# A change to a kernel

A Trainium2 kernel in raw Bass. Each change is traced through the code before it is run; then its result is given, and at the end why.

## The inputs

From the reference program:

~~~python
D_MODEL = 1024
BATCH = 1
SEQ = 256
DEPTH = 2
GRID_W = 64
CTX_LEN = 256
HEAD_DIM = 64
ATTN_SCALE = HEAD_DIM ** -0.5
BLOCK = 128
N_MIX_HEADS = D_MODEL // HEAD_DIM
A_HEADS = N_MIX_HEADS // 2
A_KV_HEADS = A_HEADS // 4
A_WINDOW = 128
B_HEADS = N_MIX_HEADS - A_HEADS
NA_KH_MAX = 8
NA_KW = 16
NA_QCOLS = 16
NA_KCOLS = 32
C_HEADS = D_MODEL // (2 * HEAD_DIM)
C_VDIM = 2 * HEAD_DIM
ROPE_THETA = 10000.0
ROPE_AXIS_DIM = HEAD_DIM // 2
FF_DIM = 256 * math.ceil(8 * D_MODEL / (3 * 256))
N_EXPERTS = 8
TOP_K = 2
EXPERT_FF = 7 * D_MODEL // 2
LN_EPS = 1e-5
N_EVEN = (DEPTH + 1) // 2
N_ODD = DEPTH // 2
DN_ALPHA = (2 * DEPTH) ** 0.25
DN_BETA = (8 * DEPTH) ** -0.25
MASK_VALUE = -1e30
A_Q = A_HEADS * HEAD_DIM
A_KV = A_KV_HEADS * HEAD_DIM
B_W = B_HEADS * HEAD_DIM
AB_SPLITS = [A_Q, A_Q + A_KV, A_Q + 2 * A_KV, A_Q + 2 * A_KV + B_W, A_Q + 2 * A_KV + 2 * B_W]
AB_IN = A_Q + 2 * A_KV + 3 * B_W
AB_OUT = A_Q + B_W
C_QK = C_HEADS * 2 * HEAD_DIM
~~~

The reference program's inputs, by name, type and shape:

~~~text
x: float32 [1, 256, 1024]
c: float32 [1, 1024]
ctx: float32 [1, 256, 1024]
c_ctx: float32 [1024]
w_mod: float32 [2, 1024, 6144]
b_mod: float32 [2, 6144]
ln_g: float32 [2, 2, 1024]
ln_b: float32 [2, 2, 1024]
w_in_ab: float32 [1, 1024, 2304]
w_out_ab: float32 [1, 1024, 1024]
sink_a: float32 [1, 8]
rpb_b: float32 [1, 8, 15, 31]
w_in_c: float32 [1, 1024, 3072]
w_out_c: float32 [1, 1024, 1024]
lam_c: float32 [1, 4, 64]
subln_c: float32 [1, 128]
w_ffn_up: float32 [1, 1024, 5632]
w_ffn_down: float32 [1, 2816, 1024]
w_router: float32 [1, 1024, 8]
w_exp_up: float32 [1, 8, 1024, 7168]
w_exp_down: float32 [1, 8, 3584, 1024]
~~~

## The kernel

This version passes the check below. Parts that the changes do not touch are left out, as marked.

~~~python
import math
from contextlib import ExitStack
import numpy as np
import concourse.bass as bass
from concourse import mybir
F32 = mybir.dt.float32
F32R = mybir.dt.float32r
U32 = mybir.dt.uint32
I32 = mybir.dt.int32
ALU = mybir.AluOpType
ACT = mybir.ActivationFunctionType
AX = mybir.AxisListType
P = 128
D = 1024
KT = D // P
# ... lines 16 to 54 left out
NS = 3
BIG = 2 * P
SLOTS = BIG + NS * LANE
# ... lines 58 to 63 left out
M_FIRST = M_SLOT + NS * NI
# ... lines 65 to 96 left out
def item_constants():
# ... lines 98 to 114 left out
    cm[:, M_3N:M_3N + NE] = NS * n[:NE]
# ... lines 116 to 118 left out
    for j in range(NS):
        cm[:, M_SLOT + j * NI:M_SLOT + (j + 1) * NI] = NS * n + j
    return cm
def trunk(nc, x, ctx_in, vecs, consts, item_consts, w_mod, ln_g, ln_b, w_in_ab, w_out_ab, sink_a, rpb, w_in_c,
          w_out_c, lam_c, subln, w_up, w_down, w_router, w_eup, w_edown, out):
    ctx = ExitStack()
    with ctx:
# ... lines 126 to 161 left out
        S = sb("S", [P, 2, 4, 512], F32, R0 + 58 * K)
# ... lines 163 to 174 left out
        GATE = sb("GATE", [P, 2, D], F32, R0 + 64 * K)
# ... lines 176 to 179 left out
        NST = EFT // 4
        up_order = [(0, 0), (0, 1), ("big", 0), (0, 2), (0, 3), (1, 0), ("big", 1), (1, 1),
                    (1, 2), (1, 3), ("big", 2), (2, 0), (2, 1), (2, 2), ("big", 3), (2, 3)]
        UPI = NS * NST
# ... lines 184 to 209 left out
        FS = sb("FS", [P, KT, NS * LANE], F32, 0)
# ... lines 211 to 224 left out
        YG = sb("YG", [P, 4, 512], F32, 0)
# ... lines 226 to 229 left out
        GS = sb("GS", [P, NS, EFT, LANE], F32, R0 + 40 * K)
        o = R0 + 40 * K + 4 * NS * EFT * LANE
# ... lines 232 to 234 left out
        SSIL = sb("SSIL", [P, NS, P], F32, o); o += 4 * NS * P
# ... lines 236 to 244 left out
        YS = sb("YS", [P, NS, 512], F32, o)
        YSH = sb("YSH", [P, NS, 512], F32R, o); o += 6144
# ... lines 247 to 277 left out
        CHOICE = SR[0:NC, 320:320 + (NS + 1) * NI]
# ... lines 279 to 281 left out
        PS = ctx.enter_context(nc.psum_tensor("PS", [P, 8, 512], F32))
# ... lines 283 to 315 left out
        for st in range(FT // 2):
# ... lines 317 to 461 left out
        s_gev = sem("gathered_modulated")
# ... lines 463 to 484 left out
        s_yg = sem("expert_out_gated")
        s_back01 = sem("back_made_zero_or_one")
        s_yh = sem("gated_out_hi_ready")
        s_ylo = sem("weighted_out_lo_ready")
# ... lines 489 to 625 left out
        def unit_at(st, j, i):
            if isinstance(i, int) and st < 2:
                return ((0, 0), (1, 0), (0, 1), (0, 2), (1, 1), (1, 2)).index((st, j))
            return NS * st + j
        def sum_bank(n):
            return 5 - n % 2
        def small_used(who, what, st, h, i):
            if isinstance(i, int):
                return s_sused, i * SPI + (SPI + small_at1.index(order1.index((who, what, st, h))) + 1)
            return s_sused, i * SPI + (SPI + small_at.index(order.index((who, what, st, h))) + 1)
# ... lines 636 to 756 left out
        def _(pe):
# ... lines 758 to 765 left out
            def mod_columns(u):
                pe.wait_ge(s_modrow, u + 1)
                bank, at = column_place(u)
                for h in range(2):
                    last = nc.tensor.transpose(PS[:, bank, at + h * P:at + (h + 1) * P], mod_row(u)[:, h, :], ident)
                last.then_inc(s_modcol, 1)
            def mod_chunk(m):
                u, q = divmod(m, MQ)
                bank, at = mod_place(u)
# ... lines 775 to 778 left out
                for k in range(2):
                    for j in range(4):
                        last = mm(PS[j * LANE:(j + 1) * LANE, bank, at:at + 256], ST[:, 2 * q + k, :], w[:, k, j, :],
# ... lines 782 to 839 left out
            def h_halves():
                for n, b in enumerate(ln_blocks(0)):
# ... lines 842 to 847 left out
                    for dt in range(KT):
                        bank, at = half_place(1, turn, dt)
                        last = nc.tensor.transpose(PS[:, bank, at + j * P:at + (j + 1) * P],
# ... lines 851 to 853 left out
            def turn_latents(n):
# ... lines 855 to 859 left out
                for dt in range(KT):
                    bank, at = half_place(2, 0, dt)
                    last = nc.tensor.transpose(PS[:, bank, at + n * P:at + (n + 1) * P],
# ... lines 863 to 865 left out
            def turn_context(part):
# ... lines 867 to 871 left out
                for dt in range(4 * part, 4 * part + 4):
                    bank, at = half_place(2, 1, dt)
                    for j in range(2):
                        last = nc.tensor.transpose(PS[:, bank, at + j * P:at + (j + 1) * P],
# ... lines 876 to 1178 left out
            def router():
# ... lines 1180 to 1210 left out
                mm(PS[0:1, 4, 0:NI], CM[0:NC, M_E:M_E + 1], CHOICE[:, NS * NI:], start=True, stop=True).then_inc(s_bte, 1)
# ... lines 1212 to 1214 left out
                n = (NS + 1) * NI
                mm(PS[0:1, 3, 32:32 + n], CM[0:NC, M_C:M_C + 1], CHOICE, start=True, stop=True)
                mm(PS[0:1, 3, 72:72 + NS * NI], CM[0:NC, M_E:M_E + 1], CHOICE[:, 0:NS * NI], start=True,
                   stop=True).then_inc(s_tb, 1)
            def gather_small(dt):
                for b in range(2):
                    last = mm(PS[:, 7 if dt < 4 else 6, dt % 4 * NS * LANE:(dt % 4 + 1) * NS * LANE],
                              X[:, 2 + b, dt * P:(dt + 1) * P], SEL[:, b, BIG:SLOTS], start=(b == 0), stop=(b == 1))
                if dt % 4 == 3:
                    last.then_inc(s_gsm, 1)
            def gather_big(dt):
                for b in range(2):
                    last = mm(PS[:, dt // 2, dt % 2 * BIG:(dt % 2 + 1) * BIG], X[:, 2 + b, dt * P:(dt + 1) * P],
                              SEL[:, b, 0:BIG], start=(b == 0), stop=(b == 1))
                if dt % 2 == 1:
                    last.then_inc(s_gat, 2)
            def gather(i, dt):
                if dt >= 2:
                    pe.wait_ge(s_gev, i * KT + (dt - 1))
                for b in range(2):
                    last = mm(PS[:, 7 if dt % 2 == 0 else 1, 0:SLOTS], X[:, 2 + b, dt * P:(dt + 1) * P],
                              SEL[:, b, 0:SLOTS], start=(b == 0), stop=(b == 1))
                last.then_inc(s_gat, 1)
            def scatter_split(bank, b, n, start, last_half=False):
                hi = YAH[:, n, :] if n < 2 else YSH[:, n - 2, :]
                lo = YLB[:, n, :] if last_half else YLO[:, n, :] if n < 4 else YLX[:, :]
                at = BACKR[:, n, b * P:(b + 1) * P]
                mm(PS[:, bank, :], at, hi, start=start, stop=False)
                return mm(PS[:, bank, :], at, lo, start=False, stop=(n == 1 + NS))
            def scatter_half(b, bank, last_half):
                for n in range(2 + NS):
                    last = scatter_split(bank, b, n, n == 0, last_half)
                last.then_inc(s_sc2, 1)
            def scatter_last(sources):
                for bank, b in ((7, 0), (1, 1)):
                    for n in sources:
                        if n == 1 + NS:
                            mm(PS[:, bank, :], BACKR[:, n, b * P:(b + 1) * P].bitcast(F32), YS[:, n - 2, :], start=False,
# ... lines 1253 to 1259 stand in the diff
                pe.wait_ge(s_ln, ln_before[3])
                pe.wait_ge(s_gate, 12)
                for dt in range(KT):
                    gather_small(dt)
                def phases(i):
                    first = isinstance(i, int)
                    def big_up(st, kq):
                        a = 4 * st + kq
                        if st == 0 and kq % 2 == 0:
                            pe.wait_ge(s_he, i * 2 + (kq // 2 + 1))
                        pe.wait_ge(s_blo, i * BPI + (BPI + a + 1))
                        wh = BH[:, a % 2, :].rearrange("p (k g n) -> p k g n", k=2, g=2)
                        wl = expert_low(big_place(a, i)).rearrange("p (k g n) -> p k g n", k=2, g=2)
                        for g in range(2):
                            if kq == 0 and st >= 1:
                                pe.wait_ge(s_bmul if g else s_bsil, i * (2 * NST) + 2 * st)
                            if kq == 0 and st == 0 and g:
                                if first:
                                    pe.wait_ge(s_gev, KT)
                                    pe.wait_ge(s_fev, KT // 2)
                                else:
                                    pe.wait_ge(s_ylo, i * 10 - 1)
                            for k in range(2):
                                kt = kq * 2 + k
                                for s in range(2):
                                    sl = slice(s * P, (s + 1) * P)
                                    last = mm3(PS[:, 2 * g + s, :], HE[:, kt, sl], LE[:, kt, sl],
                                               wh[:, k, g, :], wl[:, k, g, :], kt == 0, kt == KT - 1)
                        last.then_inc(s_bused, 1)
                    def small_up(st, j, kq):
                        n = unit_at(st, j, i)
                        q = (order1 if first else order).index((j, "u", st, kq))
                        if kq == 0:
                            if n >= 2:
                                pe.wait_ge(s_sev, i * UPI + (n - 1))
                            elif not first:
                                pe.wait_ge(s_ylo, i * 10 - 3)
                        if n == 0:
                            if first:
                                pe.wait_ge(s_gfs, kq // 2 + 1)
                            else:
                                pe.wait_ge(s_gev, i * KT + (2 * kq + 2))
                        pe.wait_ge(*expert_landed(q, i))
                        w = expert_raw(q).rearrange("p (k a n) -> p k a n", k=2, a=4)
                        for k in range(2):
                            kt = 2 * kq + k
                            for a in range(4):
                                last = mm(PS[a * LANE:(a + 1) * LANE, sum_bank(n), 0:256],
                                          FS[:, kt, j * LANE:(j + 1) * LANE], w[:, k, a, :],
# ... lines 1309 to 1318 left out
                    def big_turn(st, s):
# ... lines 1320 to 1325 left out
                        elif not first:
# ... lines 1327 to 1342 left out
                    def big_down(nh, st):
                        n = nh * NST + st
                        a = 4 * NST + n
                        pe.wait_ge(s_tl, i * (2 * NST) + (n + 1))
                        if n == 0:
                            pe.wait_ge(s_bsil, i * (2 * NST) + 2 * NST)
                        pe.wait_ge(s_blo, i * BPI + (BPI + a + 1))
                        wh, wl = kview("m", BH[:, a % 2, :]), kview("m", expert_low(big_place(a, i)))
                        for k in range(4):
                            for s in range(2):
                                sl = slice(s * P, (s + 1) * P)
                                last = mm3(PS[:, 2 * nh + s, :], TH[:, n % 2, k, sl], TL[:, n % 2, k, sl],
                                           wh[:, k, :], wl[:, k, :], st == 0 and k == 0, st == NST - 1 and k == 3)
                        last.then_inc(s_bused, 1)
                    def small_down(nh, st, j, more):
                        q = order.index((j, "d", st, nh))
                        if nh == 0:
                            pe.wait_ge(s_smul, i * UPI + (NS * st + j + 1))
                            if st == 0 and j < 2:
                                pe.wait_ge(s_sev, i * UPI + (UPI - 1 + j))
                            if st == 0 and j == 2:
                                pe.wait_ge(s_bga, i * (2 * NST) + 2 * NST - 1)
                        elif st == 0:
                            pe.wait_ge(s_ylo, i * 10 + (1, 2, 5)[j])
                        pe.wait_ge(*expert_landed(q, i))
                        w = kview("m", expert_raw(q))
                        for k in range(4):
                            last = mm(PS[k * LANE:(k + 1) * LANE, 4 + j, :], GS[:, j, st * 4 + k, :], w[:, k, :],
                                      start=(st == 0), stop=(st == NST - 1))
                        last.then_inc(s_sused, 1)
                    def up_head():
                        for kq in range(4):
                            small_up(0, 0, kq)
                        pe.wait_ge(s_selb, 1)
                        for dt in range(4):
                            gather_big(dt)
                        small_up(1, 0, 0)
# ... lines 1380 to 1389 stand in the diff
                        small_up(0, 1, 1)
                        big_up(0, 2)
                        small_up(0, 1, 2)
                        small_up(0, 1, 3)
                        small_up(0, 2, 0)
                        small_turn(2)
                        big_up(0, 3)
                        small_up(0, 2, 1)
                        small_up(0, 2, 2)
                        big_up(1, 0)
                        small_up(0, 2, 3)
                        big_turn(0, 0)
                        small_up(1, 1, 0)
                        small_turn(3)
                        big_turn(0, 1)
                        big_up(1, 1)
                        small_up(1, 1, 1)
                        back_turn(0)
                        small_up(1, 1, 2)
                        small_up(1, 1, 3)
                        big_up(1, 2)
                        small_up(1, 2, 0)
                        small_turn(4)
                        back_turn(1)
                        small_up(1, 2, 1)
                        big_up(1, 3)
                        small_up(1, 2, 2)
                        small_up(1, 2, 3)
                    def up():
                        if first:
                            up_head()
                        for st in range(2 if first else 0, NST):
                            n = NS * st
                            small_up(st, 0, 0)
                            small_up(st, 0, 1)
                            if st >= 1:
                                small_turn(n - 1)
                            big_up(st, 0)
                            small_up(st, 0, 2)
                            if st == 0 and not first:
                                pe.wait_ge(s_ylo, i * 10)
# ... lines 1431 to 1438 left out
                            big_up(st, 1)
                            small_up(st, 1, 1)
                            if st == 0 and not first:
# ... lines 1442 to 1449 left out
                            big_up(st, 2)
# ... lines 1451 to 1456 left out
                            big_up(st, 3)
                            small_up(st, 2, 3)
                    def down(more):
                        for st in range(NST):
                            small_down(0, st, 0, more)
                            small_down(0, st, 1, more)
                            if st == 0:
                                small_turn(UPI - 1)
                            big_down(0, st)
                            if st == 0:
                                big_turn(NST - 1, 0)
                                big_turn(NST - 1, 1)
                            small_down(0, st, 2, more)
                        for st in range(NST):
                            small_down(1, st, 0, more)
                            small_down(1, st, 1, more)
                            big_down(1, st)
                            if st < WITH2:
                                small_down(1, st, 2, more)
                            if st == 1:
                                pe.wait_ge(s_back01, i + 1)
                                pe.wait_ge(s_ylo, i * 10 + 5)
                                scatter_half(0, 7, False)
                            if st == 2:
                                scatter_half(1, 0, False)
                            if more and st in GATHERS:
                                if st == min(GATHERS):
                                    pe.wait_ge(s_sel, i + 2)
                                    pe.wait_ge(s_selb, i + 2)
                                    pe.wait_ge(s_myd, i * 4 + 2)
                                for dt in GATHERS[st]:
                                    gather(i + 1, dt)
                        for st in range(WITH2, NST):
                            small_down(1, st, 2, more)
                            if more:
                                for dt in TRAILING[st]:
# ... lines 1493 to 1504 stand in the diff
                last_i = last_load(pe)
                phases(0)[0]()
                with pe.Fori(0, last_i) as i:
                    phases(i)[1](True)
                    phases(i + 1)[0]()
                phases(last_i)[1](False)
            project(0)
            attention0()
            project_out(0)
            h_halves()
            ffn()
            project(1)
            attention1()
            project_out(1)
            h_router()
            router()
            experts()
        @block.scalar
        def _(act):
            fn = nc.scalar.activation
            done = [0]
            def split(upto):
                for c in range(done[0], min(upto, C_MOE)):
                    act.wait_ge(*landed("weight", c))
                    if c >= 2:
                        act.wait_ge(*used[c - 2])
                    fn(WH[:, c % 2, 0:width(c)], raw("weight", c)[:, 0:width(c)], ACT.Copy).then_inc(s_hi, 1)
                    done[0] = c + 1
            act.wait_ge(s_vtc, 1)
            for s in range(2):
                fn(ST[:, :, s], VT[:, 96 + 8 * s:104 + 8 * s], ACT.Silu).then_inc(s_silu, 1)
            def mod_row_out(u):
                bank, at = mod_place(u)
                act.wait_ge(s_modused, MQ * u + MQ)
                fn(mod_row(u), PS[:, bank, at:at + 256].rearrange("p (h q) -> p h q", h=2), ACT.Copy)\
                    .then_inc(s_modrow, 1)
# ... lines 1541 to 1699 left out
            def modulate(h, turn, dts):
                l, seg = h // 2, 3 * (h % 2)
                half, toks = half_tokens(h, turn)
                for dt in dts:
                    act.wait_ge(s_hps, h_before[h] + turn * KT + min(dt // 2 * 2 + 2, KT))
                    bank, at = half_place(h, turn, dt)
                    fn(F[:, dt, toks], PS[:, bank, at:at + CTX], ACT.Identity,
# ... lines 1707 to 1773 left out
                if i + 2 < len(units):
                    product_hi(i + 2)
                if i in (2, 4):
                    mod_row_out(MOD_PRE + MOD_ATT + i // 2 - 1)
                if i == DU + 3:
                    mod_row_out(MOD_LAST)
            root_table()
            norm_latents()
            mixer(1)
            h_router()
            act.wait_ge(s_lp, 1)
            fn(LSUM[:, :], PS[:, 4, 0:SEQ], ACT.Copy).then_inc(s_ll, 1)
            act.wait_ge(s_gx, 1)
            fn(EXD, DIF, ACT.Exp).then_inc(s_ge, 1)
            gates(3)
            act.wait_ge(*used[C_MOE - 1])
            def gathered(i, dt):
                act.wait_ge(s_gat, i * KT + (dt + 1))
                ps = PS[:, 7 if dt % 2 == 0 else 1, 0:SLOTS]
                shift, scale = MODC[:, 1, 24 + dt, 0:1], MODC[:, 1, 32 + dt, 0:1]
                fn(FE[:, dt, :], ps[:, 0:BIG], ACT.Identity, bias=shift, scale=scale)
                fn(FS[:, dt, :], ps[:, BIG:SLOTS], ACT.Identity, bias=shift, scale=scale).then_inc(s_gev, 1)
            def gathered_hi(i, kh):
                if not isinstance(i, int):
                    act.wait_ge(s_bused, i * BPI + (kh - 1))
                act.wait_ge(s_gev, i * KT + 4 * (kh + 1))
                half = slice(4 * kh, 4 * kh + 4)
                fn(HE[:, half, :], FE[:, half, :], ACT.Copy).then_inc(s_heh, 1)
            def out_hi(j, nh, i):
                if nh == 0:
                    act.wait_ge(s_back01, i + 1)
                if j == "big":
                    act.wait_ge(s_bused, i * BPI + (4 * NST + (nh + 1) * NST))
                    for s in range(2):
                        fn(YAH[:, s, :], PS[:, 2 * nh + s, :], ACT.Identity, bias=SM[:, 373:374],
                           scale=SLOTW(s)).then_inc(s_y, 1)
                else:
# ... lines 1811 to 1817 stand in the diff
            for dt in range(KT):
                act.wait_ge(s_gsm, dt // 4 + 1)
                last = fn(FS[:, dt, :], PS[:, 7 if dt < 4 else 6, dt % 4 * NS * LANE:(dt % 4 + 1) * NS * LANE],
                          ACT.Identity, bias=MODC[:, 1, 24 + dt, 0:1], scale=MODC[:, 1, 32 + dt, 0:1])
                if dt % 4 == 3:
                    last.then_inc(s_gfs, 1)
            act.wait_ge(*expert_landed(big_at1[0], 0))
            fn(BH[:, 0, :], expert_raw(big_at1[0]), ACT.Copy).then_inc(s_bhi, 1)
            for kh in range(2):
                for dt in (4 * kh, 4 * kh + 1):
                    act.wait_ge(s_gat, 4 * kh + 2)
                    fn(FE[:, dt, :], PS[:, dt // 2, dt % 2 * BIG:(dt % 2 + 1) * BIG], ACT.Identity,
                       bias=MODC[:, 1, 24 + dt, 0:1], scale=MODC[:, 1, 32 + dt, 0:1]).then_inc(s_gev, 2)
                act.wait_ge(s_fev, 2 * kh + 2)
                gathered_hi(0, kh)
            last_i = last_load(act)
            def phases(i):
                def big_hi(a):
                    act.wait_ge(*expert_landed(big_place(a, i), i))
                    if a >= 2 or not isinstance(i, int):
                        act.wait_ge(s_bused, i * BPI + (a - 1))
                    fn(BH[:, a % 2, :], expert_raw(big_place(a, i)), ACT.Copy).then_inc(s_bhi, 1)
                def big_silu(st):
                    act.wait_ge(s_bused, i * BPI + (4 * st + 4))
                    if st >= 1:
                        act.wait_ge(s_bmul, i * (2 * NST) + 2 * st)
                    for s in range(2):
                        fn(MT[:, s, :], PS[:, s, :], ACT.Silu).then_inc(s_bsil, 1)
                def big_copy(st, s):
                    act.wait_ge(s_btp, i * (2 * NST) + (2 * st + s + 1))
                    fn(GA[:, 4 * st:4 * st + 4, s * P:(s + 1) * P],
                       PS[:, big_turn_bank(st, s), :].rearrange("p (k q) -> p k q", k=4), ACT.Copy).then_inc(s_bga, 1)
                def big_product_hi(n):
                    st = n % NST
                    act.wait_ge(s_bused, i * BPI + (4 * NST + max(n - 1, 0)))
                    if n < NST:
                        act.wait_ge(s_bga, i * (2 * NST) + (2 * st + 2))
                    fn(TH[:, n % 2, :, :], GA[:, 4 * st:4 * st + 4, :], ACT.Copy).then_inc(s_th, 1)
                def small_copy(st, j):
                    n = unit_at(st, j, i)
                    act.wait_ge(*small_used(j, "u", st, 3, i))
# ... lines 1859 to 1906 left out
                        small_copy(st, 0)
                        if st >= 1:
                            big_copy(st - 1, 1)
                        big_hi(4 * st + 2)
                        small_silu(st, 0)
                        big_hi(4 * st + 3)
                        if st == 1:
                            back_copy(0)
                        if st == 2:
                            back_copy(2)
                        small_copy(st, 1)
                        big_hi(4 * st + 4)
                        small_silu(st, 1)
                        if st == 1:
                            back_copy(1)
                        big_silu(st)
                        small_copy(st, 2)
                    big_product_hi(0)
                def down(more):
                    for nh in range(2):
                        for st in range(NST):
                            n = nh * NST + st
                            if (nh, st) == (1, 0):
                                for j in (0, 1, "big", 2):
                                    out_hi(j, 0, i)
                            if n + 1 < 2 * NST:
                                big_hi(4 * NST + n + 1)
                            if n == 0:
                                small_silu(NST - 1, 2)
                                big_copy(NST - 1, 0)
                                big_copy(NST - 1, 1)
                            if n + 1 < 2 * NST:
                                big_product_hi(n + 1)
                            if more and nh == 1 and st in GATHERS and st < NST - 1:
                                if st == min(GATHERS):
                                    act.wait_ge(s_sc2, i * 4 + 2)
# ... lines 1943 to 1949 stand in the diff
                    out_hi(0, 1, i)
                    out_hi(1, 1, i)
# ... lines 1952 to 1961 stand in the diff
            phases(0)[0]()
            with act.Fori(0, last_i) as i:
                phases(i)[1](True)
                phases(i + 1)[0]()
            phases(last_i)[1](False)
            for n in range(2):
                act.wait_ge(s_var, 11 + n)
                fn(SQ[:, n:n + 1], SV[:, n:n + 1], ACT.Sqrt).then_inc(s_std, 1)
        @block.vector
        def _(dve):
            v = nc.vector
            done = [0]
            chain = [0]
            term = [0]
            chain_sem = [s_dve]
            def link(ins):
                ins.then_inc(chain_sem[0], 1)
                chain[0] += 1
                dve.wait_ge(chain_sem[0], term[0] + chain[0])
            def split(upto):
                for c in range(done[0], min(upto, C_MOE)):
                    dve.wait_ge(s_hi, c + 1)
                    n = width(c)
                    v.tensor_tensor(WL[:, c % 2, 0:n], raw("weight", c)[:, 0:n], WH[:, c % 2, 0:n].bitcast(F32),
                                    ALU.subtract).then_inc(s_lo, 1)
                    done[0] = c + 1
            dve.wait_ge(s_vt, 1)
            v.tensor_copy(VT[:, :], PS[:, 7, 0:160]).then_inc(s_vtc, 1)
            dve.wait_ge(s_vtc, 1)
            for l in range(DEPTH):
                for seg in (1, 4):
                    at = VT[:, l * 48 + seg * 8:l * 48 + seg * 8 + 8]
                    link(v.tensor_scalar(at, at, 1.0, None, ALU.add))
            def mod_columns(u):
                dve.wait_ge(s_modcol, u + 1)
                bank, at = column_place(u)
                ps = PS[:, bank, at:at + 256].rearrange("p (h j q) -> p h j q", h=2, j=4)[:, :, :, 0:2]
# ... lines 1999 to 2222 left out
            def residual_block(p, nh, b, between=None):
# ... lines 2224 to 2231 left out
                gate = GATE3[:, half] if p == 3 else GATE[:, b // 2, half]
                tmp = TMP3 if p == 3 else TMP
                link(v.tensor_tensor(tmp[:, :], y, gate, ALU.mult))
# ... lines 2235 to 2396 left out
            v.tensor_scalar(CHOICE[:, NS * NI:], CM[0:NC, M_NI:M_NI + NI], RANK, CM[0:NC, M_T0:M_T0 + 1],
# ... lines 2398 to 2410 left out
            v.tensor_copy(TAB[:, TE + NS * NI:TE + (NS + 1) * NI], PS[0:1, 4, 0:NI]).then_inc(s_tabb, 1)
# ... lines 2412 to 2416 left out
            v.tensor_scalar(CHOICE[:, 0:NS * NI], CM[0:NC, M_SLOT:M_SLOT + NS * NI], IDXC, PRES,
# ... lines 2418 to 2420 left out
            n = (NS + 1) * NI
            v.tensor_scalar(TAB[:, TC:TC + n], PS[0:1, 3, 32:32 + n], float(NC), None, ALU.add)
            v.tensor_copy(TAB[:, TE:TE + NS * NI], PS[0:1, 3, 72:72 + NS * NI]).then_inc(s_tab, 1)
# ... lines 2424 to 2426 left out
            def select(i, ready=None):
# ... lines 2428 to 2430 left out
                for b in range(2):
                    for j in range(NS):
# ... lines 2433 to 2440 left out
            def select_weighted(i):
                c, e = slot_loads(i, TC, NC), slot_loads(i, TE, NE - 1)
                dve.wait_ge(s_gat, i * KT + KT)
                for b in range(2):
                    v.tensor_scalar(SEL[:, b, 0:BIG], CM[:, M_IOTA:M_IOTA + BIG], POS[:, b, bass.ds(c[3], 1)],
                                    GW[:, b, bass.ds(e[3], 1)], ALU.is_equal, ALU.mult)
                    for j in range(NS):
                        last = v.tensor_scalar(SEL[:, b, BIG + j * P:BIG + (j + 1) * P], CM[:, M_I32:M_I32 + P],
                                               POS[:, b, bass.ds(c[j], 1)], GW[:, b, bass.ds(e[j], 1)],
                                               ALU.is_equal, ALU.mult)
                last.then_inc(s_selg, 1)
            def gathered_lo(i, kh):
                dve.wait_ge(s_heh, i * 2 + (kh + 1))
                half = slice(4 * kh, 4 * kh + 4)
                v.tensor_tensor(LE[:, half, :], FE[:, half, :], HE[:, half, :].bitcast(F32),
                                ALU.subtract).then_inc(s_he, 1)
            def add_back(part, bank, count):
                dve.wait_ge(s_sc2, count)
                v.tensor_tensor(ACC[part][:, :], ACC[part][:, :], PS[:, bank, :], ALU.add).then_inc(s_myd, 1)
            def blend(n, nh):
                b, half = 2 + n, slice(nh * 512, (nh + 1) * 512)
                if (n, nh) == (0, 0):
                    dve.wait_ge(s_myd, last_i * 4 + 4 - 2)
                    dve.wait_ge(s_gate, 12)
                link(v.tensor_tensor(TMP3[:, :], ACC[2 * n + nh][:, :], GATE3[:, half], ALU.mult))
                link(v.scalar_tensor_tensor(X[:, b, half], X[:, b, half], ALPHA, TMP3[:, :], ALU.mult, ALU.add))
                if nh == 0:
                    link(v.bn_stats(ST6[:, n, 0:6], X[:, b, half]))
            def back_weights(i):
                dve.wait_ge(s_gtc, i * 3 + 3)
                link(v.memset(SM[:, 373:374], 0.0))
                link(v.reduce_sum(SM[:, 368:373], BACK[:, :, :], AX.X))
                v.tensor_scalar(BACKR[:, :, :], BACK[:, :, :], 0.0, None, ALU.not_equal).then_inc(s_back01, 1)
            def half_lo(n, nh, i):
                dve.wait_ge(s_y, i * 10 + (10 + 5 * nh + (3, 4, 1, 2, 5)[n]))
                ps = PS[:, n, :] if nh == 0 and n < 2 else PS[:, 2 + n, :]
                hi = YAH[:, n, :] if n < 2 else YSH[:, n - 2, :]
# ... lines 2478 to 2498 stand in the diff
                for n in range(2):
                    half = X[:, 2 + n, 512:1024]
                    dve.wait_ge(s_sc2, i * 4 + 3 + n)
                    link(v.tensor_tensor(half, half, PS[:, (7, 1)[n], :], ALU.add))
                    link(v.bn_stats(ST6[:, n, 6:12], half))
                    link(v.bn_aggr(MV[:, n, :], ST6[:, n, :]))
                    v.tensor_scalar(SV[:, n:n + 1], MV[:, n, 1:2], EPS, None, ALU.add).then_inc(s_var, 1)
                dve.wait_ge(s_lnr3, 32)
                for n in range(2):
                    xb = X[:, 2 + n, :]
                    link(v.scalar_tensor_tensor(xb, xb, MV[:, n, 0:1], LNR3[:, 0, :], ALU.subtract, ALU.mult))
                    dve.wait_ge(s_std, 11 + n)
                    link(v.reciprocal(RS[:, n:n + 1], SQ[:, n:n + 1]))
                    for h in range(2):
                        cols = slice(h * 512, (h + 1) * 512)
                        v.scalar_tensor_tensor(X[:, 2 + n, cols], X[:, 2 + n, cols], RS[:, n:n + 1], LNR3[:, 1, cols],
                                               ALU.mult, ALU.add).then_inc(s_fin, 1)
            dve.wait_ge(s_gpx, 1)
            v.tensor_tensor(X[:, 3, :], X[:, 3, :], LNR[:, 1, :], ALU.add).then_inc(s_ln, 1)
            dve.wait_ge(s_tab, 1)
            select(0)
            dve.wait_ge(s_ge, 1)
            link(v.tensor_scalar(SUD, EXD, 1.0, None, ALU.add))
            link(v.reciprocal(WTOP[:, :, 0], SUD))
            link(v.tensor_tensor(WTOP[:, :, 1], EXD, WTOP[:, :, 0], ALU.mult))
            link(v.tensor_tensor(OHW, OH, WTOP.unsqueeze(3).to_broadcast([P, 2, 2, NE]), ALU.mult))
            link(v.tensor_tensor(GW, OHW[:, :, 0, :], OHW[:, :, 1, :], ALU.add))
            def gathered_odd(kh):
                for dt in (4 * kh + 2, 4 * kh + 3):
                    dve.wait_ge(s_gat, 4 * kh + 4)
                    v.tensor_scalar(FE[:, dt, :], PS[:, dt // 2, dt % 2 * BIG:(dt % 2 + 1) * BIG],
                                    MODC[:, 1, 32 + dt, 0:1], MODC[:, 1, 24 + dt, 0:1], ALU.mult, ALU.add)\
                        .then_inc(s_fev, 1)
            gathered_odd(0)
            dve.wait_ge(s_bhi, 1)
            v.tensor_tensor(expert_low(big_at1[0]), expert_raw(big_at1[0]), BH[:, 0, :].bitcast(F32), ALU.subtract)\
# ... lines 2535 to 2540 left out
            def phases(i):
                first = isinstance(i, int)
# ... lines 2543 to 2581 left out
                def up():
                    if first:
                        up_head()
                    for st in range(2 if first else 0, NST):
# ... lines 2586 to 2588 left out
                        if st == 0 and not first:
                            add_back(1, 6, i * 4 - 1)
                        big_lo(4 * st + 2)
                        small_product(st, 0)
                        if st == 0 and not first:
                            add_back(3, 6, i * 4)
                        big_lo(4 * st + 3)
                        if st == 0:
                            select_weighted(i)
                        big_lo(4 * st + 4)
                        small_product(st, 1)
                        if st == NST - 1:
                            big_product_lo(0)
                        big_product(st)
                    small_product(NST - 1, 2)
                def down(more):
                    for nh in range(2):
                        for st in range(NST):
                            n = nh * NST + st
                            if (nh, st) == (1, 0):
                                for slot in (2, 3, 0, 1, 4):
                                    half_lo(slot, 0, i)
                            if n + 1 < 2 * NST:
                                big_lo(4 * NST + n + 1)
                                big_product_lo(n + 1)
                            if (nh, st) == (0, 1):
                                back_weights(i)
                            if (nh, st) == (1, 1):
                                add_back(0, 7, i * 4 + 1)
                            if (nh, st) == (1, 2):
                                add_back(2, 0, i * 4 + 2)
                                if more:
                                    select(i + 1, i * 3 + 3)
                            if not more and nh == 1 and 3 <= st:
                                blend(*((0, 0), (1, 0), (0, 1), (1, 1))[st - 3])
                    if not more:
                        last_sums(i)
                        return
                    if more:
# ... lines 2628 to 2636 stand in the diff
            phases(0)[0]()
            with dve.Fori(0, last_i) as i:
                phases(i)[1](True)
                phases(i + 1)[0]()
            chain_sem[0], chain[0], term[0] = s_dve2, 0, 0
            phases(last_i)[1](False)
INPUTS = ["x", "ctx", "vecs", "consts", "item_consts", "w_mod", "ln_g", "ln_b", "w_in_ab", "w_out_ab", "sink_a", "rpb_b",
          "w_in_c", "w_out_c", "lam_c", "subln_c", "w_ffn_up", "w_ffn_down", "w_router", "w_exp_up", "w_exp_down"]
def in_chunks(w, axes):
    w = w.transpose(axes)
    return np.ascontiguousarray(w).reshape(*w.shape[:-2], CW)
def mod_chunks(w):
    w = w.reshape(DEPTH, MQ, 2, P, 6, 2, 4, P)
    first = w[0, :, :, :, 0:2].swapaxes(3, 4)
    units = np.concatenate([first, w[0, :, :, :, 2:6], w[1]], axis=3)
    return np.ascontiguousarray(units.transpose(3, 0, 2, 1, 5, 4, 6)).reshape(MOD_UNITS, MQ, P, CW)
def kernel(**inputs):
    import concourse.bacc as bacc
    from concourse.bass_utils import run_bass_kernel_spmd
    given = {k: np.ascontiguousarray(v) for k, v in inputs.items()}
    given["vecs"] = np.concatenate([given["b_mod"].reshape(-1, P), given["c"].reshape(-1, P),
                                    given["c_ctx"].reshape(-1, P)]
                                   + [given[n][l, j].reshape(-1, P) for l, j in ((0, 0), (0, 1), (1, 0))
                                      for n in ("ln_g", "ln_b")], axis=0)
    given["w_mod"] = mod_chunks(given["w_mod"])
    w = given["w_exp_up"].reshape(NE, 4, 2, P, 2, EFF // 512, 512).transpose((0, 5, 1, 3, 2, 4, 6))
    given["w_exp_up"] = np.ascontiguousarray(w).reshape(NE, EFF // 512, 4, P, CW)
    given["w_exp_down"] = in_chunks(given["w_exp_down"].reshape(NE, EFF // 512, 4, P, 2, 512), (0, 4, 1, 3, 2, 5))
    given["consts"] = shape_constants()
    given["item_consts"] = item_constants()
    nc = bacc.Bacc("TRN2", target_bir_lowering=False, num_devices=1)
    arrays, args = {}, []
    for name in INPUTS:
        a = given[name]
        arrays["in_" + name] = a
        args.append(nc.dram_tensor("in_" + name, a.shape, mybir.dt.from_np(a.dtype), kind="ExternalInput").ap())
    args.append(nc.dram_tensor("out_0", (1, SEQ, D), F32, kind="ExternalOutput").ap())
    trunk(nc, *args)
    return run_bass_kernel_spmd(nc, [arrays], core_ids=[0]).results[0]["out_0"]
~~~

## The check

Each version is built for the chip and then run in the instruction-level simulator with its race detector on. The run must end, and the outputs must be finite and agree with the reference within bounds. A version can fail by a data race, a semaphore race, a deadlock, NaN or inf, wrong values, a read of memory that it has not written, or a refusal by the build. The simulator fills memory that was never written with NaN and refuses most reads of bytes that still belong to an earlier tile.

## Change 1, to the kernel above

~~~diff
--- before.py
+++ after.py
@@ -1253,7 +1253,7 @@
                                stop=True)\
                                 .then_inc(s_sc2, 1)
                         else:
-                            scatter_split(bank, b, n, n == 0)
+                            scatter_split(bank, b, n, n == 2)
             def experts():
                 pe.wait_ge(s_tab, 1)
                 pe.wait_ge(s_sel, 1)
@@ -1380,10 +1380,10 @@
                         for dt in range(4, KT):
                             gather_big(dt)
                         small_up(1, 0, 1)
-                        big_up(0, 0)
                         small_up(1, 0, 2)
                         small_turn(0)
                         small_up(1, 0, 3)
+                        big_up(0, 0)
                         big_up(0, 1)
                         small_up(0, 1, 0)
                         small_turn(1)
@@ -1493,12 +1493,13 @@
                                     gather(i + 1, dt)
                             if not more and st == NST - 2:
                                 pe.wait_ge(s_myd, i * 4 + 1)
-                                pe.wait_ge(s_ylo, i * 10 + 7)
-                                scatter_last((0, 1))
-                            if not more and st == NST - 1:
-                                pe.wait_ge(s_ylo, i * 10 + 9)
-                                scatter_last((2, 3))
+                                pe.wait_ge(s_ylo, i * 10 + 6)
+                                scatter_last((2,))
                         if not more:
+                            pe.wait_ge(s_ylo, i * 10 + 8)
+                            scatter_last((0, 1))
+                            pe.wait_ge(s_ylo, i * 10 + 9)
+                            scatter_last((3,))
                             pe.wait_ge(s_ylo, i * 10 + 10)
                             scatter_last((4,))
                     return up, down
@@ -1811,7 +1812,7 @@
                     act.wait_ge(*small_used(j, "d", NST - 1, nh, i))
                     fn(YSH[:, j, :], PS[:, 4 + j, :], ACT.Identity, bias=SM[:, 373:374], scale=SLOTW(2 + j)).then_inc(s_y, 1)
             def out_last_hi(n):
-                act.wait_ge(s_yg, n + 1)
+                act.wait_ge(s_yg, (2, 3, 1, 4)[n])
                 hi = YAH[:, n, :] if n < 2 else YSH[:, n - 2, :]
                 fn(hi, YG[:, n, :], ACT.Identity, bias=SM[:, 373:374], scale=SLOTW(n)).then_inc(s_yh, 1)
             act.wait_ge(s_tab, 1)
@@ -1943,7 +1944,7 @@
                                 for dt in GATHERS[st]:
                                     gathered(i + 1, dt)
                     if not more:
-                        for n in range(4):
+                        for n in (2, 0, 1, 3):
                             out_last_hi(n)
                         fn(SM[:, 247:248], SM[:, 246:247], ACT.Sqrt)
                         return
@@ -1952,10 +1953,10 @@
                     for dt in GATHERS[NST - 1]:
                         gathered(i + 1, dt)
                     gathered_hi(i + 1, 0)
+                    phases(i + 1)[2](0)
                     for dt in TRAILING[4] + TRAILING[5]:
                         gathered(i + 1, dt)
                     out_hi("big", 1, i)
-                    phases(i + 1)[2](0)
                     gathered_hi(i + 1, 1)
                     out_hi(2, 1, i)
                 return up, down, big_hi
@@ -2478,21 +2479,23 @@
                 lo = YLB[:, n, :] if nh == 1 else YLO[:, n, :] if n < 4 else YLX[:, :]
                 v.scalar_tensor_tensor(lo, ps, SLOTW(n), hi.bitcast(F32), ALU.mult, ALU.subtract).then_inc(s_ylo, 1)
             def last_lo(n):
-                dve.wait_ge(s_yh, n + 1)
+                dve.wait_ge(s_yh, (2, 3, 1, 4)[n])
                 hi = YAH[:, n, :] if n < 2 else YSH[:, n - 2, :]
                 v.scalar_tensor_tensor(YLO[:, n, :], YG[:, n, :], SLOTW(n), hi.bitcast(F32), ALU.mult, ALU.subtract)\
                     .then_inc(s_ylo, 1)
             def last_sums(i):
                 gate = GATE3[:, 512:1024]
+                def small_last(j):
+                    dve.wait_ge(*small_used(j, "d", NST - 1, 1, i))
+                    v.tensor_tensor(YG[:, 2 + j, :], PS[:, 4 + j, :], gate, ALU.mult).then_inc(s_yg, 1)
+                small_last(0)
+                last_lo(2)
                 dve.wait_ge(s_bused, i * BPI + BPI)
                 for s in range(2):
                     v.tensor_tensor(YG[:, s, :], PS[:, 2 + s, :], gate, ALU.mult).then_inc(s_yg, 1)
-                for s in range(2):
-                    last_lo(s)
-                for j in range(NS - 1):
-                    dve.wait_ge(*small_used(j, "d", NST - 1, 1, i))
-                    v.tensor_tensor(YG[:, 2 + j, :], PS[:, 4 + j, :], gate, ALU.mult).then_inc(s_yg, 1)
-                    last_lo(2 + j)
+                small_last(1)
+                for n in (0, 1, 3):
+                    last_lo(n)
                 dve.wait_ge(*small_used(NS - 1, "d", NST - 1, 1, i))
                 v.scalar_tensor_tensor(YS[:, NS - 1, :], PS[:, 3 + NS, :], SLOTW(1 + NS), gate, ALU.mult, ALU.mult)\
                     .then_inc(s_ylo, 1)
@@ -2628,9 +2631,9 @@
                         for slot in (2, 3):
                             half_lo(slot, 1, i)
                         gathered_lo(i + 1, 0)
+                        phases(i + 1)[2](0)
                         for slot in (0, 1):
                             half_lo(slot, 1, i)
-                        phases(i + 1)[2](0)
                         gathered_lo(i + 1, 1)
                         half_lo(4, 1, i)
                 return up, down, big_lo
~~~

### Trace

1. The hunks, in order.
 - `scatter_last` source start flag: `n == 0` becomes `n == 2` (banks 7 and 1).
 - `up_head` on PE: `big_up(0, 0)` moves behind `small_up(1, 0, 2)`, `small_turn(0)`, `small_up(1, 0, 3)`.
 - PE tail of the last `down`: sources now go (2), (0, 1), (3), (4), with `s_ylo` waits 6, 8, 9, 10.
 - ACT `out_last_hi`: `s_yg` waits (2, 3, 1, 4)[n], called in the order 2, 0, 1, 3.
 - ACT tail with `more`: `phases(i + 1)[2](0)`, which is `big_hi(0)` of the next load, moves ahead of the trailing `gathered` calls and of `out_hi("big", 1, i)`.
 - DVE `last_lo`: `s_yh` waits (2, 3, 1, 4)[n]. `last_sums` is reordered.
 - DVE tail with `more`: `big_lo(0)` moves ahead of `half_lo` for slots 0 and 1.

2. Start flag. The first source issued is now 2. On bank 7 and then bank 1, the hi matmul has `start=True` and the lo matmul `start=False`. Sources 0, 1, 3 and 4 then accumulate. One start per bank, and it comes first, so the written bits are cleared once. No other group is opened in 7 or 1 in that tail: `small_down(1, 6, 2)` writes bank 4 + 2 = 6. Sound.

3. Counts of the last load. DVE increments `s_yg` for YG[2] (1), YG[0] (2), YG[1] (3), YG[3] (4). ACT waits 1 for n=2, 2 for n=0, 3 for n=1, 4 for n=3, in that same order. `s_yh` then rises 1 to 4 for 2, 0, 1, 3, and `last_lo` waits 1, 2, 3, 4 for them. `s_ylo` stands at i*10+5 after the five `half_lo(·, 0)`. Then come 6 (source 2), 7 (0), 8 (1), 9 (3), 10 (the YS write). The PE waits 6, 8, 9, 10 match each source. Each semaphore has one incrementing engine here.

4. Does PE at st = NST - 2 wait for its own later work? EFF = 3584, so EFT = 28, NST = 7. `s_ylo` 6 needs `small_last(0)`, which waits for `small_down(1, 6, 0)`. That ran in the first `for st in range(NST)` loop, while the new wait stands in `for st in range(WITH2, NST)`. No cycle. The final DVE wait needs `small_down(1, 6, 2)`, which follows only the source 2 scatter.

5. Overwrites in the last load. YSH[0] and YLO[2] were read by `scatter_half` at st 1 and 2. The `s_sused` value waited by `small_last(0)` comes from a later matmul, and the Trainium skill says matmuls complete in program order. Bank 1 was read by `half_lo(1, 0)`, covered by PE's earlier wait at i*10 + 5. Bank 7 is covered by `s_myd` i*4+1. YG lies at byte 0, over FS: the FS readers are up-phase matmuls, also earlier on PE. These accesses close.

6. `up_head`. Could `small_turn(0)` or the load of (0,"u",1,3) depend on `big_up(0, 0)`? The ACT `up_head`, `small_turn`, `order1` and the ring depth are left out, so this stays undecided. The order within the small uses and within the big uses is kept, so the `s_sused` and `s_bused` counts keep their meaning. `big_up(0, 0)` still waits for `s_he`, `s_blo`, and, at g = 1, `s_gev` KT.

7. ACT tail, own waits. `big_hi(0)` for load i+1 waits `s_bused` at (i+1)*BPI - 1. BPI is 4*7 + 14 = 42, so 41 uses of load i are done, and a = 40 was the last user of BH[0]. BH is safe. It also waits for its chunk to land. Whether that landing needs a slot freed after the trailing gathers depends on the ring depth, which is left out.

8. ACT tail, what others inferred from the old position. Before the change ACT ran: `gathered_hi(i + 1, 0)`, the trailing `gathered`, `out_hi("big", 1, i)`, `big_hi(0)`. The `s_bhi` increment therefore came after every `gathered` read. Now `s_bhi` is given before the trailing ones. Who relied on it?
 `gather(i, dt)` writes `PS[:, 7 if dt % 2 == 0 else 1, 0:SLOTS]`. `gathered_hi(i+1, 1)` stands after the trailing calls and needs all eight, and TRAILING is the last set, so dt = 7 is among them: bank 1. ACT reads it in `gathered(i + 1, 7)`, completing `s_gev` at (i+1)*8 + 8.

9. Next writer of bank 1 on PE. After the trailing gathers and `small_down(1, ·, 2)`, PE enters `up()` of load i+1. Call that load m. Its waits are:
 - `small_up(0, 0, 0)`: `s_ylo` m*10 - 3 and `s_gev` m*8 + 2;
 - `small_up(0, 0, 1)`: `s_gev` m*8 + 4;
 - `big_up(0, 0)`: `s_he` m*2 + 1, `s_blo` for a = 0.

 Then g = 0 has no further wait: `kq == 0 and st >= 1` is false, and the st == 0 wait is only `and g`. The matmuls write `PS[:, 2 * g + s, :]`, so banks 0 and 1, with start set.

10. Does any of those waits cover `gathered(m, 7)`?
 - `s_gev` m*8+4 covers dt 0 to 3. `gather(m, 7)` itself waited for m*8+6, so dt 0 to 5. Neither reaches dt 7.
 - `s_he` m*2+1 comes from `gathered_lo(m, 0)`, after `s_heh` from `gathered_hi(m, 0)`, which precedes the trailing calls.
 - `s_ylo` m*10-3 is half_lo slots 2 and 3, resting on `out_hi(0, 1, i)` and `out_hi(1, 1, i)`, also earlier on ACT.
 - `s_blo`: DVE `big_lo(0)` now follows `gathered_lo(m, 0)` directly. Its source is `s_bhi` from `big_hi(0)`, now before the trailing reads on ACT. Before, DVE also passed `half_lo` slots 0 and 1 first, resting on `out_hi("big", 1)`, again after those reads. Both routes are gone.
 - `expert_landed` is a load's landing, tied to chunk uses.

 The wait `s_ylo` m*10 - 1 would cover it through `out_hi("big", 1)`, but it stands at g = 1, after the g = 0 writes of bank 1.

11. Is that path taken? There are 256 tokens with TOP_K 2, so 512 assignments, and one load holds BIG + 3*32 = 352. At least two loads are needed, so `last_i` is at least 1 and the `more=True` tail runs. PE may write bank 1 while ACT still reads dt = 7 from it. The Trainium skill also describes a TensorE write beside a ScalarE read on one bank and quadrant as a collision.

12. Other effects of the DVE move. `half_lo(0, 1)` and `half_lo(1, 1)` read banks 2 and 3, which PE writes only at g = 1 after `s_ylo` m*10 - 1, the ninth increment, still slot 1. That one holds.

13. Weighing. The last-load reorder is consistent in every printed count. The head reorder and the landing of the early big chunk have a small unseen deadlock risk. The certain fault on the printed lines is bank 1: the ACT read in `gathered(i + 1, 7)` and the PE write in `big_up(0, 0)` of the next load have lost their only ordering. The forecast is a data race.

Verdict before the run: it fails with a data race (chance of passing: 7 in 100).

### Result

The version failed with a data race.

~~~text
PsumBankConflict: PSUM bank conflict (core 0): PE WRITE(PS) and the earlier Activation READ(PS) both use PSUM bank 1, partitions 0-31, and nothing orders them: the earlier instruction is Activation instruction #638 and engine PE is only synchronized with Activation instructions through #634.
Prior Instruction I-14784 : ACT Activation out=[dt.float32@FS_93_set+672:[[768, 128], [1, 96]]] in=[dt.float32@PS_set+768:[[4096, 128], [1, 96]], dt.float32@MODC_60_set+158:[[192, 128], [1, 1]], dt.float32@MODC_60_set+174:[[192, 128], [1, 1]], 0] func=ActivationFunctionType.Identity  update:S[gathered_modulated]++1
Current Instruction I-10614 :  PE Matmult out=[dt.float32@PS_set+512:[[4096, 128], [1, 512]]] in=[dt.float32r@BH_100_set:[[4096, 128], [1, 512]], dt.float32r@HE_96_set+128:[[2048, 128], [1, 128]]] start_tensor_calc=True stop_tensor_calc=False tile_size=(128, 128) tile_position=(0, 0) 
~~~

## Trying a fix

Steps 8 to 10 found this fault. `PS_set+768` into `FS_93_set+672` is `gathered(m, 7)` on bank 1; the Matmult at `PS_set+512` is `big_up(0, 0)`, g = 0, s = 1. Activation #634 ends dt = 5. A direct `s_gev` wait keeps the early `big_hi(0)`.

~~~diff
--- before.py
+++ after.py
@@ -1274,4 +1274,6 @@
                             if kq == 0 and st >= 1:
                                 pe.wait_ge(s_bmul if g else s_bsil, i * (2 * NST) + 2 * st)
+                            if kq == 0 and st == 0 and not g and not first:
+                                pe.wait_ge(s_gev, i * KT + KT)
                             if kq == 0 and st == 0 and g:
                                 if first:
~~~

The count `i * KT + KT` is reached only after ACT's reads for dt = 6 and 7, so banks 7 and 1 are both free before the g = 0 writes. All eight gathers precede the wait on PE, and ACT's trailing reads need nothing from this `big_up`, so no cycle arises. The first load keeps its own waits. The remaining risk is the reordered last load or a left-out line that leaned on the old order; the printed counts agree. Chance of passing: 88 in 100.

The patched version passed the check.

The run bears out the cause and the forecast; the patched version was not run on a chip. The wait cures the fault and keeps every move of change 1. It gives up overlap between the trailing reads and the g = 0 matmuls into banks 0 and 1, and bank 0 gets that wait although only bank 1 needs it. The reordered last load passed only together with the rest. The try's reading of Activation #634 rests on `TRAILING`, which is left out: if the trailing calls begin at dt = 6, #634 is `big_hi(0)` and not the end of dt = 5. Either way the reads of dt = 6 and 7 come after it.

## Why change 1 failed

The rule comes from the message, and the Trainium skill's PSUM page says that a TensorE write and a ScalarE read of one bank and quadrant at once collide, with wrong data. In the passing kernel the late `big_hi(0)`, and `half_lo` of slots 0 and 1, carried the order to PE through `s_blo`. A run on a chip could give wrong values whenever the two overlap (not run).

The trace in hindsight. The forecast was right. Steps 8 to 10 decided it: they found that `s_bhi` had moved ahead of the dt = 7 read and checked the printed PE waits before the g = 0 write of bank 1. Recounted, m*8+6, m*10-3, m*10-1, BPI = 42 and the 41 finished uses all hold. Steps 6 and 7 left the head order and the chunk landing open because `order1`, the ACT head and the ring depth are left out. The patched version keeps both changes and passes, which settles them for the simulator. Step 5 closed YG over FS from the printed readers only; other tensors at those bytes are not printed. Step 4 puts `small_down(1, 6, 0)` in the first `for st in range(NST)` loop of `down`; it is in the second. That loop also ends before the new wait, so the conclusion of step 4 stands.

To carry over. When a producer's step is moved earlier on its queue, list every access that used to precede its semaphore increment, and check that each one is still ordered, by a direct wait or through another engine, before the consumer's conflicting access, including across the boundary between two loop trips. In PSUM any access by another engine to the same bank and quadrant conflicts; in SBUF, an access to the same bytes where at least one of the two writes.
